# A change to a kernel

A Trainium2 kernel in raw Bass. Each change is traced through the code before it is run; then its result is given, and at the end why.

## The inputs

From the reference program:

~~~python
D_MODEL = 2048
BATCH = 1
SEQ = 256
DEPTH = 1
DEC_BATCH = 8
DEC_SEQ = 1
PAST_LEN = 2048
PAGE_SIZE = 128
HEAD_DIM = 64
N_HEADS_A = 16
N_KV_A = 2
G_A = N_HEADS_A // N_KV_A
N_HEADS_B = 16
D_A = N_HEADS_A * HEAD_DIM
D_B = N_HEADS_B * HEAD_DIM
D_MIX = D_A + D_B
D_IN = D_A + 2 * N_KV_A * HEAD_DIM + 3 * D_B
WINDOW_A = 128
DILATIONS = ((128, 1), (512, 4), (2048, 16))
WINDOW_B_MAX = 2048
ROT_DIM = HEAD_DIM // 4
ROPE_THETA = 500000.0
D_FF = 5632
CONV_W = 3
BLOCK = 128
EPS = 1e-6
NEG = -1e30
kernel_name = 'hymba_swa_sink_dilated_convffn_step'
_drawn_inputs = setup_inputs
def setup_inputs(seed: int = 0) -> dict:
    key = jax.random.key(seed)
    ks = jax.random.split(key, 24)
    def nrm(k, shape, scale):
        return jax.random.normal(k, shape, jnp.float32) * scale
    na = min(WINDOW_A, PAST_LEN)
    nbf = min(WINDOW_B_MAX, PAST_LEN)
    return {
        'x_prompt': nrm(ks[0], (BATCH, SEQ, D_MODEL), 1.0),
        'x_sample': nrm(ks[1], (DEC_BATCH, DEC_SEQ, D_MODEL), 1.0),
        'cache_a_k': nrm(ks[2], (DEPTH, DEC_BATCH, na, N_KV_A, HEAD_DIM), 1.0),
        'cache_a_v': nrm(ks[3], (DEPTH, DEC_BATCH, na, N_KV_A, HEAD_DIM), 1.0),
        'cache_b_k': nrm(ks[4], (DEPTH, DEC_BATCH, nbf, N_HEADS_B, HEAD_DIM), 1.0),
        'cache_b_v': nrm(ks[5], (DEPTH, DEC_BATCH, nbf, N_HEADS_B, HEAD_DIM), 1.0),
        'state_conv': nrm(ks[6], (DEPTH, DEC_BATCH, CONV_W - 1, D_FF), 1.0),
        'w_in': nrm(ks[7], (DEPTH, D_MODEL, D_IN), D_MODEL ** -0.5),
        'w_out': nrm(ks[8], (DEPTH, D_MIX, D_MODEL), D_MIX ** -0.5),
        'attn_sinks': nrm(ks[9], (DEPTH, N_KV_A, G_A), 0.5),
        'g_out_a': 1.0 + nrm(ks[10], (DEPTH, D_A), 0.05),
        'g_out_b': 1.0 + nrm(ks[11], (DEPTH, D_B), 0.05),
        'g_pre_mix': 1.0 + nrm(ks[12], (DEPTH, D_MODEL), 0.05),
        'g_post_mix': 1.0 + nrm(ks[13], (DEPTH, D_MODEL), 0.05),
        'g_pre_ffn': 1.0 + nrm(ks[14], (DEPTH, D_MODEL), 0.05),
        'g_post_ffn': 1.0 + nrm(ks[15], (DEPTH, D_MODEL), 0.05),
        'w_gate': nrm(ks[16], (DEPTH, D_MODEL, D_FF), D_MODEL ** -0.5),
        'w_up': nrm(ks[17], (DEPTH, D_MODEL, D_FF), D_MODEL ** -0.5),
        'conv_w': nrm(ks[18], (DEPTH, CONV_W, D_FF), CONV_W ** -0.5),
        'conv_b': nrm(ks[19], (DEPTH, D_FF), 0.02),
        'w_down': nrm(ks[20], (DEPTH, D_FF, D_MODEL), D_FF ** -0.5),
    }
def setup_inputs(seed=0):
    import zlib
    import numpy as np
    out = dict(_drawn_inputs(seed))
    spreads = {}
    factors = {'attn_sinks': 4.401, 'conv_b': 4.979}
    for name, (base, spread) in spreads.items():
        noise = np.random.default_rng([zlib.crc32(name.encode()), seed]).standard_normal(out[name].shape)
        drawn = base * np.exp(spread * noise) if base else spread * noise
        out[name] = __import__('jax').numpy.asarray(drawn.astype(out[name].dtype))
    for name, factor in factors.items():
        out[name] = (out[name] * factor).astype(out[name].dtype)
    return out
~~~

## The kernel

This version passes the check below. Parts that the changes do not touch are left out, as marked.

~~~python
from contextlib import ExitStack
import numpy as np
import concourse.bass as bass
from concourse import mybir
F32 = mybir.dt.float32
F32R = mybir.dt.float32r
ALU = mybir.AluOpType
ACT = mybir.ActivationFunctionType
AX = mybir.AxisListType
P = 128
D_MODEL, D_FF = 2048, 5632
HD, H_A, KV_A, H_B = 64, 16, 2, 16
SEQ, NDEC, PAST = 256, 8, 2048
TOK = SEQ + NDEC
ROW = 320
GROW = 288
STEP = 8
ROT, THETA, EPS = 16, 500000.0, 1e-6
SCALE = HD ** -0.5
WINDOW_A = 128
DILATIONS = ((128, 1), (512, 4), (2048, 16))
NEG = 1e30
MT = D_MODEL // P
OT = 8
# ... lines 25 to 41 left out
B_GU = B_OUTB + N_OUTB
B_DOWN = B_GU + N_GU
# ... lines 44 to 50 stand in the diff
C_SINK = 80
C_SROW = C_SINK + H_A
C_CW = C_SROW + 1
C_CB = C_CW + 3 * FT
C_ST = C_CB + FT
N_PAR = C_ST + FT * 16
T_COS, T_SIN, T_MA, T_MB, T_MD = 0, TOK, 2 * TOK, 2 * TOK + 384, 2 * TOK + 768
# ... lines 58 to 66 stand in the diff
PAIRS = 16
FIRST = 8
WARM = 12
X_PARTS = ((0, 2), (2, 4), (4, 8), (8, 12), (12, 16))
def part_in(n):
    return (n % 2, n // 2) if n < FIRST else (n // 4, n % 4)
def group_end(gi):
# ... lines 74 to 79 stand in the diff
    for gi in range(G_IN):
        add(group_end(gi), "evac", gi)
    for g in range(G_OUT):
        add(N_IN + 2 * g + 2, "evac", G_IN + g)
    add(4, "ss")
    add(5, "ss2")
# ... lines 86 to 91 stand in the diff
        add(n + 1, "R", p)
# ... lines 93 to 114 stand in the diff
    add(79, "NF", 1)
    for j in range(OT):
        add(54 + j, "G", 0, j, j + 1)
    for j in range(0, OT, 2):
        add(80 + j // 2, "G", 1, j, j + 2)
# ... lines 120 to 126 stand in the diff
    def __init__(self, eng, sem):
        self.eng, self.sem, self.n, self.at = eng, sem, 0, 0
    def do(self, ins):
        ins.then_inc(self.sem, 1)
        self.n += 1
        return self.n
    def need(self, n):
        self.eng.wait_ge(self.sem, self.at + n)
    def step(self, ins):
        self.need(self.do(ins))
    def loop(self, i, per):
        self.at, self.start, self.per = i * per, self.n, per
    def end(self, trips):
        assert self.n - self.start == self.per
        self.at = 0
        self.n = self.start + trips * self.per
def build(nc, d):
    ctx = ExitStack()
    with ctx:
        def sem(name):
            return ctx.enter_context(nc.semaphore(name))
        def sb(name, shape, dt=F32, into=ctx):
            return into.enter_context(nc.sbuf_tensor(name, shape, dt))
# ... lines 150 to 154 left out
        ident = sb("ident", [P, P])
        ones = sb("ones", [P, P])
# ... lines 157 to 164 left out
        yT = sb("yT", [P, MT, ROW])[:, :, 0:TOK]
        with ExitStack() as att:
            def sa(name, shape, dt=F32):
# ... lines 168 to 186 stand in the diff
            vnA = sa("vnA", [P, 2, P])
            oT1 = sa("oT1", [P, OT, TOK])
            sq4 = sa("sq4", [P, 4, TOK])
            part = sa("part", [P, 2, TOK])
            Sm = sa("Sm", [P, 4, 384])
            PT = sa("PT", [P, 2, 384])
# ... lines 193 to 199 stand in the diff
                KtA = sb("KtA", [P, NDEC, KA], F32, a2)
                VtA = sb("VtA", [65, 2, NDEC, P], F32, a2)
# ... lines 202 to 209 stand in the diff
                sqx = sb("sqx", [P, MT, TOK], F32, over)
            sb("align_g", [P, 16], F32, ffn)
            gg = sb("gg", [P, FT * 2 * GROW + 2 * STEP], F32R, ffn)
            steps = gg[:, 0:2 * (2 * GROW + STEP)].rearrange("p (k c) -> p k c", k=2)
# ... lines 214 to 220 left out
        def hidden(part, i):
            rows, k = (steps, slice(0, 2)) if isinstance(i, int) and i == 0 else (level, bass.ds(i * 2, 2))
            return rows[:, k, GROW * part:GROW * part + TOK]
        def hidden_tile(part, kt):
            rows = steps if isinstance(kt, int) and kt < 2 else level
            return rows[:, kt, GROW * part:GROW * part + TOK]
        U_dec = U[:, :, SEQ + 2:NU].rearrange("p k (s c) -> p k s c", c=3)
        def per_head(c):
            return small[:, c:c + 8].rearrange("p (t a b) -> p t a b", t=2, a=2)
        mn, ll, es, rl = (per_head(c) for c in (0, 16, 32, 48))
# ... lines 231 to 237 stand in the diff
        x_landed = [sem(f"x_landed{c}") for c in range(len(X_PARTS))]
        gains_landed, par_landed = sem("gains_landed"), sem("par_landed")
# ... lines 240 to 250 left out
        evac_done = sem("evac_done")
        misc_ready = sem("misc_ready")
        misc_free = sem("misc_free")
        scores_ready = sem("scores_ready")
# ... lines 255 to 263 left out
        q_zero = sem("q_zero")
# ... lines 265 to 279 stand in the diff
        rB_ready = sem("rB_ready")
        state_ready, u_ready, tap_ready, conv_ready = (sem(n) for n in ("state_ready", "u_ready", "tap_ready", "conv_ready"))
        u_kept = sem("u_kept")
        gelu_ready, up_taken, g_ready, gh_ready, gl_ready = (
            sem(n) for n in ("gelu_ready", "up_taken", "g_ready", "gh_ready", "gl_ready"))
# ... lines 285 to 352 left out
        def _(act):
# ... lines 354 to 362 left out
            def stage(kind, *a):
# ... lines 364 to 366 left out
                elif kind == "ss2":
                    act.wait_ge(misc_ready, misc(kind, *a) + 1)
                    act.wait_ge(const_ready, 1)
                    free_misc(nc.scalar.activation(rms[:], ps[:, B_M, 0:TOK], ACT.Sqrt, bias=eps[:],
                                                   scale=1.0 / (32 * D_MODEL)))
                elif kind == "vtr":
                    T, = a
                    act.wait_ge(misc_ready, misc(kind, *a) + 1)
                    if 2 <= T < 4:
                        act.wait_ge(pv_ready, vn_free(T))
                    if T == 4:
                        nc.scalar.copy(vnA[:], ps[:, B_M, 0:256].rearrange("p (b c) -> p b c", b=2)).then_inc(misc_free, 1)
                    else:
                        nc.scalar.copy(vn[:, T % 2], ps[:, B_M].rearrange("p (b c) -> p b c", b=2)).then_inc(misc_free, 1)
# ... lines 381 to 392 stand in the diff
                        hd = 2 * p + h
# ... lines 394 to 397 left out
                        nc.scalar.activation(Sm[:, hd % 4, P:384], Sm[:, hd % 4, P:384], ACT.Exp, scale=-1.0,
                                             bias=m[:, 1:2], accum_out=ll[:, p % 2, h, 1:2]).then_inc(exp_ready, 1)
# ... lines 400 to 413 left out
                elif kind == "aS":
                    act.wait_ge(a_min, 1)
                    nc.scalar.activation(aP[:], ps[:, B_M, 0:KA], ACT.Exp, scale=-1.0, bias=amn,
                                         accum_out=al).then_inc(misc_free, 1)
                    nc.scalar.activation(aes, aes, ACT.Exp).then_inc(a_exp, 1)
                elif kind == "aR":
                    act.wait_ge(misc_ready, misc(kind, *a) + 1)
                    line.do(nc.scalar.copy(aPT[0:65, 0:128], ps[0:65, B_M, 0:128]))
                    nc.scalar.copy(aPT[0:64, 128:256], ps[0:64, B_M, 128:256]).then_inc(misc_free, 1)
# ... lines 423 to 464 stand in the diff
                    nc.scalar.activation(rms[:], ps[:, B_M, 0:TOK], ACT.Sqrt, bias=eps[:],
# ... lines 466 to 471 stand in the diff
                        nc.scalar.activation(dst, oT[X][:, j], ACT.Copy,
                                             scale=par[:, C_GOUT + 8 * X + j:C_GOUT + 8 * X + j + 1]).then_inc(oh_ready, 1)
# ... lines 474 to 477 left out
            def high(c):
                act.wait_ge(x_landed[c], 16)
                for j in range(*X_PARTS[c]):
                    nc.scalar.activation(hh[:, j], xT[:, j], ACT.Copy,
                                         scale=par[:, C_GPM + j:C_GPM + j + 1]).then_inc(xh_ready, 1)
# ... lines 483 to 618 left out
        def _(dve):
# ... lines 620 to 627 left out
            def rotate(dst, src, n, scale):
                cos, sin = wide(tab[:, T_COS:T_COS + TOK], n), wide(tab[:, T_SIN:T_SIN + TOK], n)
                line.do(V.scalar_tensor_tensor(r1[:, 0:n], src, scale, cos, ALU.mult, ALU.mult))
                line.do(V.stream_shuffle(sh[:, 0:n], src, SWAP))
                if n == 1:
                    V.tensor_tensor(vT[:, 0], ps[:, 1, 0:TOK], rB[:], ALU.mult).then_inc(kv_taken, 1)
                line.need(line.n)
                line.step(V.scalar_tensor_tensor(sh[:, 0:n], sh[:, 0:n], scale, sin, ALU.mult, ALU.mult))
                return V.tensor_tensor(dst, r1[:, 0:n], sh[:, 0:n], ALU.add)
            def evac(gi):
                dve.wait_ge(weights_used, group_end(gi))
                b = 2 * (gi % 2)
                src = ps[:, b:b + 2, 0:TOK]
# ... lines 641 to 645 left out
                if kind == "kvA":
                    line.step(rotate(kA[:].unsqueeze(1), src[:, 0:1], 1, 1.0))
                    line.do(V.tensor_copy(kdup[0:64, 0], kA[0:64]))
                    line.do(V.tensor_copy(kdup[64:128, 0], kA[0:64]))
# ... lines 650 to 681 stand in the diff
                    evac(*a)
                elif kind == "ss2":
                    dve.wait_ge(misc_free, misc(kind, *a) + 1)
                    dve.wait_ge(misc_ready, misc(kind, *a) + 1)
# ... lines 686 to 733 left out
                elif kind == "aO":
                    dve.wait_ge(misc_ready, misc(kind, *a) + 1)
                    for kv in range(2):
                        for half in range(2):
                            for q in range(2):
                                h0 = 8 * kv + half
                                ins = V.tensor_copy(
                                    oT0[64 * half:64 * half + 64, 4 * kv:4 * kv + 4, SEQ + q:TOK:2],
                                    ps[64 * kv:64 * kv + 64, B_M, 144 * q:144 * q + P].rearrange(
                                        "p (j c) -> p j c", c=32)[:, :, h0:h0 + 7:2].rearrange("p j i -> p i j"))
                                if (kv, half, q) == (1, 1, 1):
# ... lines 745 to 760 stand in the diff
                elif kind == "G":
                    X, j0, j1 = a
                    for j in range(j0, j1):
                        V.tensor_tensor(oT[X][:, j], oT[X][:, j], rms[:], ALU.mult).then_inc(o_normed, 1)
                    for j in range(j0, j1):
                        dve.wait_ge(o_normed, OT * X + j + 1)
# ... lines 767 to 943 left out
        def _(pool):
            line = Line(pool, pool_line)
            G = nc.gpsimd
            def stage(kind, *a):
                if kind == "evac":
# ... lines 949 to 952 left out
                    if what == "kvA":
                        pool.wait_ge(evac_done, gi + 1)
                        G.dma_start(d["out_ka"], kA[:]).then_inc(other_stored, 16)
                        G.dma_start(d["out_va"], vT[:, 0]).then_inc(v_stored, 16)
                    elif what == "kB":
                        pool.wait_ge(evac_done, gi + 1)
                        G.dma_start(d["out_kb"][t], ks[:, t % 2]).then_inc(kv_stored[t % 2], 16)
                    elif what == "vB":
# ... lines 961 to 999 stand in the diff
                    G.dma_start(VtA[0:64], d["va"]).then_inc(VtA_landed, 16)
                    pool.wait_ge(misc_free, misc("vdec") + 1)
                    G.dma_start(VtA[64:65, 0], vdec[:]).then_inc(VtA_full, 16)
                    line.do(G.memset(VtA[64:65, 1], 0.0))
                    line.do(G.memset(aPT[64:65, P:256], 0.0))
                    pool.wait_ge(KtA_landed, 16)
# ... lines 1006 to 1022 stand in the diff
            def clear_squares():
                G.memset(sqa[:], 0.0).then_inc(ysq_used, 1)
            pool.wait_ge(misc_free, len(MISC))
            pool.wait_ge(par_landed, 16)
            clear_squares()
            with pool.Fori(0, G_OUT - 2) as i:
                pool.wait_ge(ysq_ready, i + 1)
                pool.wait_ge(ysq_used, i + 1)
                G.tensor_tensor(sqa[:], sqa[:], sq[:], ALU.add).then_inc(ysq_used, 1)
# ... lines 1032 to 1066 left out
        def _(pe):
# ... lines 1068 to 1097 left out
            def take_misc(kind, *a):
                n = misc(kind, *a)
                if n:
                    pe.wait_ge(misc_free, n)
            def stage(kind, *a):
                if kind == "ss":
# ... lines 1104 to 1106 left out
                        ins = quarter_sums(xsq, q)
                    ins.then_inc(misc_ready, 1)
# ... lines 1109 to 1121 stand in the diff
                    take_misc(kind, *a)
                    w = 2 if T < 4 else 1
# ... lines 1124 to 1131 left out
                elif kind == "S":
                    p, = a
                    t, m = p // 2 % 4, p % 2
                    pe.wait_ge(evac_done, GI[("qA" if p < 8 else "kB", t)] + 1)
                    if p:
                        pe.wait_ge(masked_ready, 2 * p)
                    if p > 1:
                        pe.wait_ge(o_taken, p - 1)
# ... lines 1140 to 1146 stand in the diff
                        nc.tensor.matmul(ps[:, B_S + h, P:384], q[:, P:SEQ], k[:, 0:SEQ], start=True,
                                         stop=True).then_inc(scores_ready, 1)
# ... lines 1149 to 1192 left out
                elif kind == "aV":
# ... lines 1194 to 1197 left out
                    for q in range(2):
                        for c in range(2):
                            for j in range(4):
                                ins = nc.tensor.matmul(ps[32 * j:32 * j + 32, B_M, P * q:P * q + P],
# ... lines 1202 to 1253 stand in the diff
                    nc.tensor.matmul(ps[:, 4, 0:P], ones[:], ones[:], start=True, stop=True)
# ... lines 1255 to 1442 left out
    tab = np.zeros((P, N_TAB), np.float32)
    q = np.arange(P)[:, None]
    def count(dist):
        return sum(((dist >= 0) & (dist <= w) & (dist % s == 0)).astype(int) for w, s in DILATIONS)
# ... lines 1447 to 1452 left out
    half = ROT // 2
# ... lines 1454 to 1468 left out
    return np.array(sorted(dist, reverse=True))
def kernel(**inputs):
# ... lines 1471 to 1473 left out
    asc = np.ascontiguousarray
# ... lines 1475 to 1477 left out
    arrays = {
        "x": asc(x.T.reshape(MT, P, TOK).transpose(1, 0, 2)),
        "ident": np.eye(P, dtype=np.float32),
        "tab": shape_tables(),
    }
# ... lines 1483 to 1490 left out
    ], axis=1))
# ... lines 1492 to 1497 left out
        arrays[n] = asc(w.transpose(3, 0, 2, 1, 4)).reshape(4 * G_FF, P, CH)
    w = v["w_down"][0].reshape(FT, P, 2, CH)
    arrays["w_down"] = asc(w.transpose(2, 0, 1, 3)).reshape(2 * FT, P, CH)
    k = v["cache_a_k"][0].reshape(NDEC, WINDOW_A, P).transpose(2, 0, 1)
    arrays["ka"] = asc(np.concatenate([k[:, :, 0:64], np.zeros((P, NDEC, 1), np.float32), k[:, :, 64:]], axis=2))
# ... lines 1503 to 1512 stand in the diff
    }
# ... lines 1514 to 1519 left out
    ka, va = r["out_ka"].T.reshape(TOK, KV_A, HD), r["out_va"].T.reshape(TOK, KV_A, HD)
    kb, vb = (r[n].transpose(3, 0, 2, 1).reshape(TOK, H_B, HD) for n in ("out_kb", "out_vb"))
# ... lines 1522 to 1533 left out
~~~

## The check

Each version is built for the chip and then run in the instruction-level simulator with its race detector on. The run must end, and the outputs must be finite and agree with the reference within bounds. A version can fail by a data race, a semaphore race, a deadlock, NaN or inf, wrong values, a read of memory that it has not written, or a refusal by the build. The simulator fills memory that was never written with NaN and refuses most reads of bytes that still belong to an earlier tile.

## Change 1, to the kernel above

~~~diff
--- before.py
+++ after.py
@@ -44,7 +44,9 @@
 KEYS_B = 320
 KB = KEYS_B + 1
 KA = WINDOW_A + 1
-KSPLIT_B = ((0, 128), (128, 256), (256, KB))
+PIECE = 4
+PIECES = HD // PIECE
+ON_DVE = 2
 KSPLIT_A = ((0, 65), (65, KA))
 C_GPM, C_GQM, C_GPF, C_GQF = 0, 16, 32, 48
 C_GOUT = 64
@@ -58,9 +60,9 @@
 N_TAB = T_MD + KB
 SWAP = list(range(8, 16)) + list(range(0, 8)) + list(range(16, 32))
 def groups_in():
-    order = [("kvA", 0, 4)] + [("qA", t, t) for t in range(4)]
+    order = [("kvA", 0, 4)] + [("qA", t, t) for t in range(4)] + [("qB", t, 5 + t) for t in range(4)]
     for t in range(4):
-        order += [("qB", t, 5 + t), ("kB", t, 9 + t), ("vB", t, 13 + t)]
+        order += [("kB", t, 9 + t), ("vB", t, 13 + t)]
     return order
 GROUPS = groups_in()
 GI = {(kind, t): gi for gi, (kind, t, _) in enumerate(GROUPS)}
@@ -74,6 +76,14 @@
     if gi < 2:
         return FIRST - 1 + gi
     return 4 * (gi + 1) if gi < G_IN else N_IN + 2 * (gi - G_IN + 1)
+K_STEPS = (26, 28, 31, 33, 35, 37, 39, 41)
+V_STEPS = (43, 46, 47, 50, 51, 54, 55, 58, 59, 62, 63, 66, 67, 70, 71, 72)
+K_SLOT = (0, 1, 2, 0, 1, 2, 0, 1)
+V_SLOT = (4, 5, 0, 1, 2, 3, 4, 5, 2, 3, 4, 5, 2, 3, 4, 5)
+def slot_use(slots, i):
+    return slots[:i + 1].count(slots[i])
+def slot_next(slots, i):
+    return slots.index(slots[i], i + 1) if slots[i] in slots[i + 1:] else None
 def make_plan():
     plan = {n: [] for n in range(-1, N_ATT + 1)}
     add = lambda n, *s: plan[n].append(s)
@@ -86,6 +96,9 @@
     add(8, "vtr", 4)
     add(9, "vdec")
     add(9, "aload")
+    for i, n in enumerate(V_STEPS):
+        add(n, "v", i)
+        add(n + 1, "va", i)
     for p in range(PAIRS):
         n = 9 + 4 * p
         add(n, "S", p)
@@ -93,22 +106,24 @@
         add(n + 2, "T", p, 0)
         add(n + 3, "T", p, 1)
         add(n + 5, "O", p)
-    add(22, "aS")
-    add(24, "aR")
-    add(26, "aV")
-    add(27, "aO")
+    add(21, "aS")
+    add(23, "aR")
+    add(24, "aV")
+    add(25, "aO")
     for t in range(4):
-        e = 12 * t + 32
-        add(e + 1, "vtr", t)
-        add(e + 2, "vdx", t)
-        if t == 3:
-            places = ((-3, -2, 0, 4, 5), (1, 3, 6, 8, 9))
-        else:
-            places = ((-3, -2, 0, 5, 7), (4, 6, 8, 9, 11))
-        for v, steps in enumerate(places):
-            for kind, at in zip(("qsel", "bS", "bR", "bV", "bO"), steps):
-                add(e + at, kind, 2 * t + v)
-    for X, q, n in ((0, 0, 28), (0, 1, 46), (1, 0, 59), (1, 1, 77)):
+        add(25 + 4 * t, "qsel", t)
+        add(45 + 8 * t, "vtr", t)
+        add(41 + 8 * t, "ksel", t)
+        add(45 + 8 * t, "vsel", t)
+    for u, n in enumerate(K_STEPS):
+        add(n, "bS", u)
+    add(42, "bP")
+    add(66, "bX")
+    add(67, "bE")
+    add(70, "bW")
+    add(74, "bF")
+    add(75, "bO")
+    for X, q, n in ((0, 0, 42), (0, 1, 46), (1, 0, 59), (1, 1, 77)):
         add(n, "sq", X, q)
         add(n + 1, "N", X, q)
     add(48, "NF", 0)
@@ -120,7 +135,7 @@
     return plan
 PLAN = make_plan()
 MISC = [s for n in sorted(PLAN) for s in PLAN[n]
-        if s[0] in ("ss", "ss2", "vtr", "vdx", "vdec", "aS", "aR", "aV", "aO", "bS", "bR", "bV", "bO", "N", "NF")]
+        if s[0] in ("ss", "ss2", "vtr", "vdec", "aS", "aR", "aV", "aO", "bX", "bW", "bO", "N", "NF") or s == ("bS", OT - 1)]
 def misc(kind, *args):
     return MISC.index((kind,) + args)
 class Line:
@@ -168,19 +183,27 @@
                 return sb(name, shape, dt, att)
             tab = sa("tab", [P, N_TAB])
             sb("align_o", [P, 40], F32, att)
+            with ExitStack() as over:
+                K0 = sb("K0", [P, NDEC, KEYS_B], F32, over)
             oBh = sa("oBh", [P, OT, ROW], F32R)[:, :, 0:TOK]
             with ExitStack() as over:
                 oT0 = sb("oT0", [P, OT, ROW], F32, over)[:, :, 0:TOK]
             oBl = sa("oBl", [P, OT, ROW], F32R)[:, :, 0:TOK]
-            qs = sa("qs", [P, 4, 2, TOK])
             ks = sa("ks", [P, 2, 2, TOK])
             vT = sa("vT", [P, 2, TOK])
             vn = sa("vn", [P, 2, 2, 256])
             vdec = sa("vdec", [NDEC, P])
-            v8 = sa("v8", [NDEC, 256])
-            Qsel = sa("Qsel", [P, 260])
+            with ExitStack() as over:
+                pm = sb("pm", [P, 2, PIECE - ON_DVE, KEYS_B], F32, over)
+                junk = sb("junk", [P, KEYS_B], F32, over)
+                oV = sb("oV", [P, HD], F32, over)
+                vS = sb("vS", [P, HD], F32, over)
+                oF = sb("oF", [P, P], F32, over)
+            Qsel = sa("Qsel", [P, OT, 260])
             QselA = sa("QselA", [P, 288])
-            pT = sa("pT", [P, 384])
+            QK = sa("QK", [P, P])
+            Vall = sa("Vall", [P, P])
+            sqd = sa("sqd", [P, 4, NDEC])
             oR = sa("oR", [P, 256])
             kA = sa("kA", [P, TOK])
             kdup = sa("kdup", [P, KV_A, TOK])
@@ -193,7 +216,7 @@
             r1 = sa("r1", [P, 2, TOK])
             sh = sa("sh", [P, 2, TOK])
             small = sa("small", [P, 128])
-            bP = sa("bP", [P, KB])
+            bP = sa("bP", [P, KEYS_B])
             with ExitStack() as a2:
                 xsq = sb("xsq", [P, MT, TOK], F32, a2)
             with ExitStack() as a2:
@@ -202,8 +225,11 @@
                 aP = sb("aP", [P, KA], F32, a2)
                 aPT = sb("aPT", [65, 256], F32, a2)
             with ExitStack() as a2:
-                Kt = sb("Kt", [P, NDEC, KB], F32, a2)
-                Vk = sb("Vk", [P, 3, NDEC, P], F32, a2)
+                K2 = sb("K2", [P, NDEC, KEYS_B], F32, a2)
+                sb("align_k", [P, 912], F32, a2)
+                K1 = sb("K1", [P, NDEC, KEYS_B], F32, a2)
+            Kt = (K0, K1, K2)
+            Vt = [k[:, PIECE * c:PIECE * c + PIECE] for k in Kt for c in range(2)]
         NU = SEQ + 2 + 3 * NDEC
         with ExitStack() as ffn:
             with ExitStack() as over:
@@ -231,7 +257,8 @@
         oT = (oT0, oT1)
         amn, al, aes, ari = (small[:, c:c + 1] for c in (74, 75, 76, 77))
         bmn, bl = (small[:, c:c + 1] for c in (78, 79))
-        bri = [small[:, c:c + 1] for c in (80, 81)]
+        bx, bm, bll, br = (small[:, c:c + 1] for c in (102, 103, 106, 107))
+        be, ber = small[:, 104:106], small[:, 108:110]
         sinkn = small[:, 82:82 + H_A + 1]
         ps = ctx.enter_context(nc.psum_tensor("ps", [P, 8, 512], F32))
         B_S, B_T, B_M = 4, 6, 7
@@ -265,15 +292,18 @@
         kv_stored = [sem(f"kv_stored{c}") for c in range(2)]
         v_stored = sem("v_stored")
         KtA_landed, VtA_landed, VtA_full = sem("KtA_landed"), sem("VtA_landed"), sem("VtA_full")
-        Kt_landed = sem("Kt_landed")
-        Vk_landed, Vk_full = sem("Vk_landed"), sem("Vk_full")
-        qsel_ready = sem("qsel_ready")
+        Kt_landed = [sem(f"Kt_landed{c}") for c in range(3)]
+        Vt_landed = [sem(f"Vt_landed{c}") for c in range(6)]
+        scores_added = sem("scores_added")
+        qsel_ready, ksel_ready, vsel_ready = sem("qsel_ready"), sem("ksel_ready"), sem("vsel_ready")
+        v_row, v_prod, v_sum = sem("v_row"), sem("v_prod"), sem("v_sum")
+        self_arg, self_exp, o_rows = sem("self_arg"), sem("self_exp"), sem("o_rows")
         norm_a = sem("norm_a")
         squares_ready = sem("squares_ready")
         o_normed, oh_ready, o1_ready, o2_ready = sem("o_normed"), sem("oh_ready"), sem("o1_ready"), sem("o2_ready")
         aq_ready = sem("aq_ready")
         a_min, a_exp, a_p, aV_done = sem("a_min"), sem("a_exp"), sem("a_p"), sem("aV_done")
-        b_exp, b_rec = sem("b_exp"), sem("b_rec")
+        b_exp = sem("b_exp")
         ysq_ready, ysq_used = sem("ysq_ready"), sem("ysq_used")
         x1_ready, h2h_ready, h2l_ready = sem("x1_ready"), sem("h2h_ready"), sem("h2l_ready")
         sum_ready = sem("sum_ready")
@@ -381,12 +411,6 @@
                 elif kind == "vdec":
                     act.wait_ge(misc_ready, misc(kind) + 1)
                     nc.scalar.copy(vdec[:], ps[0:NDEC, B_M, 0:P]).then_inc(misc_free, 1)
-                elif kind == "vdx":
-                    t, = a
-                    act.wait_ge(misc_ready, misc(kind, *a) + 1)
-                    if t:
-                        act.wait_ge(Vk_full, 16 * 2 * t)
-                    nc.scalar.copy(v8[:], ps[0:NDEC, B_M, 0:256]).then_inc(misc_free, 1)
                 elif kind == "S":
                     p, = a
                     for h in range(2):
@@ -423,42 +447,48 @@
                 elif kind == "aV":
                     act.wait_ge(misc_ready, misc(kind, *a) + 1)
                     nc.scalar.copy(oR[:], ps[:, B_M, 0:256]).then_inc(misc_free, 1)
-                elif kind == "bS":
-                    u, = a
-                    act.wait_ge(misc_free, misc(kind, *a) + 1)
-                    if u:
-                        act.wait_ge(misc_ready, misc("bR", u - 1) + 1)
+                elif kind == "bP":
+                    act.wait_ge(misc_free, misc("bS", OT - 1) + 1)
                     nc.scalar.activation(bP[:], bP[:], ACT.Exp, scale=-1.0, bias=bmn, accum_out=bl).then_inc(b_exp, 1)
-                elif kind == "bR":
-                    act.wait_ge(misc_ready, misc(kind, *a) + 1)
-                    line.do(nc.scalar.copy(pT[:, 0:256], ps[:, B_M, 0:256]))
-                    nc.scalar.copy(pT[0:65, 256:384], ps[0:65, B_M, 256:384]).then_inc(misc_free, 1)
-                elif kind == "bV":
-                    u, = a
-                    act.wait_ge(misc_ready, misc(kind, *a) + 1)
-                    act.wait_ge(b_rec, u + 1)
-                    nc.scalar.activation(oR[:], ps[:, B_M, 0:256], ACT.Copy, scale=bri[u % 2]).then_inc(misc_free, 1)
+                elif kind == "va":
+                    i, = a
+                    act.wait_ge(v_prod, i + 1)
+                    for k in range(PIECE - ON_DVE):
+                        x, d0 = pm[:, i % 2, k], PIECE * i + ON_DVE + k
+                        ins = nc.scalar.activation(x, x, ACT.Copy, accum_out=oV[:, d0:d0 + 1])
+                        if k + 1 < PIECE - ON_DVE:
+                            line.do(ins)
+                    ins.then_inc(v_sum, 1)
+                elif kind == "bE":
+                    act.wait_ge(self_arg, 1)
+                    nc.scalar.activation(be, be, ACT.Exp).then_inc(self_exp, 1)
                 elif kind == "bO":
-                    u, = a
                     act.wait_ge(misc_ready, misc(kind, *a) + 1)
                     for h in range(2):
-                        ins = nc.scalar.copy(
-                            oT1[64 * h:64 * h + 64, u, SEQ:TOK].rearrange("p (q j) -> p q j", q=2),
-                            ps[64 * h:64 * h + 64, B_M, 0:260].rearrange("p (q r) -> p q r", q=2)[:, :, h:h + 97:32])
-                        if h == 0:
-                            line.do(ins)
+                        half = slice(64 * h, 64 * h + 64)
+                        for q in range(2):
+                            ins = nc.scalar.copy(
+                                oT1[half, :, SEQ + 4 * q:SEQ + 4 * q + 4],
+                                ps[half, B_M, 0:P].rearrange("p (j u c) -> p u j c", j=4, u=OT)[:, :, :, 2 * q + h])
+                            if (h, q) != (1, 1):
+                                line.do(ins)
                     ins.then_inc(misc_free, 1)
                 elif kind == "sq":
                     X, q = a
                     act.wait_ge(o_taken, 8 * X + 4 * q + 4)
-                    act.wait_ge(misc_free, (misc("bO", 4 * q + 3) if X else misc("aO")) + 1)
+                    if (X, q) != (1, 0):
+                        act.wait_ge(misc_free, misc("bO" if X else "aO") + 1)
                     if (X, q) != (0, 0):
                         act.wait_ge(misc_ready, (misc("N", X, 0) if q else misc("N", 0, 1)) + 1)
-                    nc.scalar.activation(sq4[:], oT[X][:, 4 * q:4 * q + 4], ACT.Square).then_inc(squares_ready, 1)
+                    c = SEQ if (X, q) == (1, 0) else TOK
+                    if (X, q) == (1, 1):
+                        line.do(nc.scalar.activation(sqd[:], oT1[:, 0:4, SEQ:TOK], ACT.Square))
+                    nc.scalar.activation(sq4[:, :, 0:c], oT[X][:, 4 * q:4 * q + 4, 0:c], ACT.Square).then_inc(squares_ready, 1)
                 elif kind == "N":
                     X, q = a
                     act.wait_ge(misc_ready, misc(kind, *a) + 1)
-                    nc.scalar.copy(part[:, q], ps[:, B_M, 0:TOK]).then_inc(misc_free, 1)
+                    c = SEQ if (X, q) == (1, 0) else TOK
+                    nc.scalar.copy(part[:, q, 0:c], ps[:, B_M, 0:c]).then_inc(misc_free, 1)
                 elif kind == "NF":
                     X, = a
                     act.wait_ge(misc_ready, misc(kind, *a) + 1)
@@ -466,6 +496,9 @@
                                          scale=1.0 / (32 * OT * P)).then_inc(misc_free, 1)
                 elif kind == "G":
                     X, j0, j1 = a
+                    if (X, j0) == (0, 0):
+                        act.wait_ge(v_prod, 4)
+                        act.wait_ge(v_row, 4 * ON_DVE)
                     for j in range(j0, j1):
                         act.wait_ge(o_normed, OT * X + j + 1)
                         dst = hh[:, j] if X else oBh[:, j]
@@ -650,32 +683,33 @@
                     line.do(V.tensor_copy(kdup[0:64, 1], kA[64:128]))
                     V.tensor_copy(kdup[64:128, 1], kA[64:128]).then_inc(evac_done, 1)
                 elif kind == "qB":
-                    dve.wait_ge(scores_ready, 4 * t + 4)
-                    rotate(qs[:, t], src, 2, -SCALE).then_inc(evac_done, 1)
+                    rotate(oT1[:, 2 * t:2 * t + 2], src, 2, -SCALE).then_inc(evac_done, 1)
                 elif kind == "qA":
-                    line.step(rotate(qs[:, t], src, 2, -SCALE))
+                    line.step(rotate(oT0[:, 2 * t:2 * t + 2], src, 2, -SCALE))
                     kv = t // 2
                     if t == 0:
-                        dve.wait_ge(q_zero, 2)
+                        dve.wait_ge(q_zero, 1)
                     for half in range(2):
                         h0 = 8 * kv + 4 * (t % 2) + half
                         for q in range(2):
                             ins = V.tensor_copy(
                                 QselA[64 * kv:64 * kv + 64, 144 * q:144 * q + P].rearrange(
                                     "p (j c) -> p j c", c=32)[:, :, h0:h0 + 3:2].rearrange("p j i -> p i j"),
-                                qs[64 * half:64 * half + 64, t, :, SEQ + q:TOK:2])
+                                oT0[64 * half:64 * half + 64, 2 * t:2 * t + 2, SEQ + q:TOK:2])
                             if (half, q) != (1, 1):
                                 line.do(ins)
                     ins.then_inc(evac_done, 1)
                 elif kind == "kB":
                     if t >= 2:
                         dve.wait_ge(scores_ready, 16 + 4 * (t - 2) + 4)
-                        dve.wait_ge(qsel_ready, 3 * (2 * t - 2))
+                        dve.wait_ge(ksel_ready, 4 * (t - 1))
                         dve.wait_ge(kv_stored[t % 2], 16)
                     rotate(ks[:, t % 2], src, 2, 1.0).then_inc(evac_done, 1)
                 else:
                     dve.wait_ge(v_stored, 16 * (t + 1))
-                    dve.wait_ge(misc_ready, (misc("vdx", t - 1) if t else misc("vdec")) + 1)
+                    dve.wait_ge(misc_ready, (misc("vtr", t - 1) if t else misc("vdec")) + 1)
+                    if t:
+                        dve.wait_ge(vsel_ready, 4 * t)
                     V.tensor_tensor(vT[:], src, wide(rB[:]), ALU.mult).then_inc(evac_done, 1)
             def stage(kind, *a):
                 if kind == "evac":
@@ -745,16 +779,44 @@
                                     ins.then_inc(misc_free, 1)
                                 else:
                                     line.do(ins)
-                elif kind == "bS":
-                    u, = a
+                elif kind == "bP":
+                    dve.wait_ge(misc_ready, misc("bS", OT - 1) + 1)
+                    V.tensor_tensor_reduce(
+                        out=bP[:], in0=ps[:, B_M, 0:KEYS_B], in1=tab[:, T_MD:T_MD + KEYS_B], scale=1.0, scalar=NEG,
+                        op0=ALU.add, op1=ALU.min, accum_out=bmn).then_inc(misc_free, 1)
+                elif kind == "v":
+                    i, = a
+                    dve.wait_ge(b_exp, 1)
+                    dve.wait_ge(Vt_landed[V_SLOT[i]], 16 * slot_use(V_SLOT, i))
+                    for k in range(ON_DVE):
+                        d0 = PIECE * i + k
+                        if d0:
+                            dve.wait_ge(v_row, ON_DVE * i + k)
+                        V.tensor_tensor_reduce(
+                            out=junk[:], in0=Vt[V_SLOT[i]][:, k], in1=bP[:], scale=1.0, scalar=0.0,
+                            op0=ALU.mult, op1=ALU.add, accum_out=oV[:, d0:d0 + 1]).then_inc(v_row, 1)
+                elif kind == "bX":
                     dve.wait_ge(misc_ready, misc(kind, *a) + 1)
-                    if u:
-                        dve.wait_ge(b_exp, u)
-                    V.tensor_tensor_reduce(
-                        out=bP[:], in0=ps[:, B_M, 0:KB], in1=tab[:, T_MD:T_MD + KB], scale=1.0, scalar=NEG,
-                        op0=ALU.add, op1=ALU.min, accum_out=bmn).then_inc(misc_free, 1)
-                    dve.wait_ge(b_exp, u + 1)
-                    V.reciprocal(bri[u % 2], bl).then_inc(b_rec, 1)
+                    V.tensor_tensor(bx, ps[:, B_M, 0:1], tab[:, T_MD + KEYS_B:T_MD + KB], ALU.add).then_inc(misc_free, 1)
+                    dve.wait_ge(misc_free, misc(kind, *a) + 1)
+                    line.step(V.tensor_tensor(bm, bx, bmn, ALU.min))
+                    line.do(V.tensor_tensor(be[:, 0:1], bm, bmn, ALU.subtract))
+                    V.tensor_tensor(be[:, 1:2], bm, bx, ALU.subtract).then_inc(self_arg, 1)
+                elif kind == "bE":
+                    dve.wait_ge(self_exp, 1)
+                    line.step(V.scalar_tensor_tensor(bll, bl, be[:, 0:1], be[:, 1:2], ALU.mult, ALU.add))
+                    line.step(V.reciprocal(br, bll))
+                    line.step(V.tensor_scalar(ber, be, br, None, ALU.mult))
+                elif kind == "bW":
+                    dve.wait_ge(misc_ready, misc(kind, *a) + 1)
+                    V.tensor_scalar(vS[:], ps[:, B_M, 0:HD], ber[:, 1:2], None, ALU.mult).then_inc(misc_free, 1)
+                elif kind == "bF":
+                    dve.wait_ge(v_row, ON_DVE * PIECES)
+                    dve.wait_ge(v_sum, PIECES)
+                    dve.wait_ge(misc_free, misc("bW") + 1)
+                    for h in range(2):
+                        V.scalar_tensor_tensor(oF[:, HD * h:HD * h + HD], oV[:], ber[:, 0:1], vS[:],
+                                               ALU.mult, ALU.add).then_inc(o_rows, 1)
                 elif kind == "NF":
                     dve.wait_ge(misc_free, misc(kind, *a) + 1)
                     line.step(V.reciprocal(rms[:], rms[:]))
@@ -961,39 +1023,65 @@
                         pool.wait_ge(evac_done, gi + 1)
                         G.dma_start(d["out_vb"][t], vT[:]).then_inc(v_stored, 16)
                 elif kind == "qsel":
-                    u, = a
-                    t, v = u // 2, u % 2
-                    pool.wait_ge(Kt_landed, 16 * (u + 1))
+                    t, = a
+                    pool.wait_ge(evac_done, GI[("qB", t)] + 1)
+                    for u in (2 * t, 2 * t + 1):
+                        place = Qsel[:, u].rearrange("p (q r) -> p q r", q=2)
+                        q2 = oT1[:, u, SEQ:TOK].rearrange("p (q j) -> p q j", q=2)
+                        for h in range(2):
+                            G.tensor_copy(place[64 * h:64 * h + 64, :, 4 * u + h:4 * u + h + 97:32],
+                                          q2[64 * h:64 * h + 64]).then_inc(qsel_ready, 1)
+                            pool.wait_ge(qsel_ready, 2 * u + h + 1)
+                elif kind == "ksel":
+                    t, = a
                     pool.wait_ge(evac_done, GI[("kB", t)] + 1)
-                    if u:
-                        pool.wait_ge(qsel_ready, 3 * u)
-                    G.tensor_copy(Kt[:, :, KEYS_B], ks[:, t % 2, v, SEQ:TOK]).then_inc(qsel_ready, 1)
-                    place = Qsel[:].rearrange("p (q r) -> p q r", q=2)
-                    q2 = qs[:, t, v, SEQ:TOK].rearrange("p (q j) -> p q j", q=2)
-                    for h in range(2):
-                        pool.wait_ge(qsel_ready, 3 * u + 1 + h)
-                        G.tensor_copy(place[64 * h:64 * h + 64, :, h:h + 97:32],
-                                      q2[64 * h:64 * h + 64]).then_inc(qsel_ready, 1)
+                    for u in (2 * t, 2 * t + 1):
+                        for h in range(2):
+                            half = slice(64 * h, 64 * h + 64)
+                            G.tensor_tensor(row_columns(QK, u, h),
+                                            oT1[half, u, SEQ:TOK].rearrange("p (q j) -> p q j", q=2),
+                                            ks[half, t % 2, u % 2, SEQ:TOK].rearrange("p (q j) -> p q j", q=2),
+                                            ALU.mult).then_inc(ksel_ready, 1)
+                            pool.wait_ge(ksel_ready, 2 * u + h + 1)
+                elif kind == "vsel":
+                    t, = a
+                    pool.wait_ge(evac_done, GI[("vB", t)] + 1)
+                    for u in (2 * t, 2 * t + 1):
+                        for h in range(2):
+                            G.tensor_copy(row_columns(Vall, u, h),
+                                          vT[64 * h:64 * h + 64, u % 2, SEQ:TOK].rearrange(
+                                              "p (q j) -> p q j", q=2)).then_inc(vsel_ready, 1)
+                            pool.wait_ge(vsel_ready, 2 * u + h + 1)
                 elif kind == "bS":
                     u, = a
                     if u + 1 < OT:
-                        pool.wait_ge(misc_ready, misc(kind, *a) + 1)
-                        load_K(u + 1)
+                        pool.wait_ge(scores_added, u + 1)
+                    else:
+                        pool.wait_ge(misc_ready, misc(kind, u) + 1)
+                    nxt = slot_next(K_SLOT, u)
+                    if nxt is not None:
+                        load_K(nxt)
+                    else:
+                        for i, slot in enumerate(V_SLOT[0:6]):
+                            if slot // 2 == K_SLOT[u]:
+                                load_V(i)
                 elif kind == "aV":
                     pool.wait_ge(misc_ready, misc(kind, *a) + 1)
-                    load_K(0)
-                    load_V(0)
-                elif kind == "vdx":
-                    t, = a
-                    pool.wait_ge(misc_free, misc(kind, *a) + 1)
-                    load_vself(2 * t)
-                elif kind == "bV":
-                    u, = a
-                    if u + 1 < OT:
-                        pool.wait_ge(misc_ready, misc(kind, *a) + 1)
-                        load_V(u + 1)
-                        if u % 2 == 0:
-                            load_vself(u + 1)
+                    load_K(2)
+                elif kind == "v":
+                    i, = a
+                    pool.wait_ge(b_exp, 1)
+                    pool.wait_ge(Vt_landed[V_SLOT[i]], 16 * slot_use(V_SLOT, i))
+                    if i > 1:
+                        pool.wait_ge(v_sum, i - 1)
+                    G.tensor_tensor(pm[:, i % 2], Vt[V_SLOT[i]][:, ON_DVE:PIECE],
+                                    bP[:].unsqueeze(1).to_broadcast([P, PIECE - ON_DVE, KEYS_B]),
+                                    ALU.mult).then_inc(v_prod, 1)
+                    pool.wait_ge(v_prod, i + 1)
+                    nxt = slot_next(V_SLOT, i)
+                    if nxt is not None:
+                        pool.wait_ge(v_row, ON_DVE * (i + 1))
+                        load_V(nxt)
                 elif kind == "aload":
                     pool.wait_ge(misc_ready, misc("ss") + 1)
                     G.dma_start(KtA[:], d["ka"]).then_inc(KtA_landed, 16)
@@ -1006,17 +1094,18 @@
                     pool.wait_ge(evac_done, GI[("kvA", 0)] + 1)
                     line.need(line.n)
                     G.tensor_copy(KtA[:, :, 64], kA[:, SEQ:TOK]).then_inc(aq_ready, 1)
+                    load_K(0)
+                    load_K(1)
+            def row_columns(x, u, h):
+                return x[64 * h:64 * h + 64].rearrange("p (j r) -> p r j", j=4)[:, 4 * u + h:4 * u + h + 3:2]
             def load_K(u):
-                G.dma_start(Kt[:], d["kb"][u]).then_inc(Kt_landed, 16)
-            def load_V(u):
-                G.dma_start(Vk[:, 0:2], d["vb"][u, :, 0:2]).then_inc(Vk_landed, 16)
-                G.dma_start(Vk[0:64, 2], d["vb"][u, 0:64, 2]).then_inc(Vk_landed, 16)
-            def load_vself(u):
-                v = u % 2
-                G.dma_start(Vk[64:65, 2], v8[:, P * v:P * v + P]).then_inc(Vk_full, 16)
-            G.memset(Qsel[:], 0.0).then_inc(q_zero, 1)
+                G.dma_start(Kt[K_SLOT[u]][:], d["kb"][u]).then_inc(Kt_landed[K_SLOT[u]], 16)
+            def load_V(i):
+                G.dma_start(Vt[V_SLOT[i]], d["vb"][:, PIECE * i:PIECE * i + PIECE]).then_inc(Vt_landed[V_SLOT[i]], 16)
             G.memset(QselA[:], 0.0).then_inc(q_zero, 1)
-            pool.wait_ge(q_zero, 2)
+            for x in (Qsel, QK, Vall):
+                G.memset(x[:], 0.0).then_inc(q_zero, 1)
+            pool.wait_ge(q_zero, 4)
             for n in range(N_ATT + 1):
                 for s in PLAN[n]:
                     stage(*s)
@@ -1109,13 +1198,6 @@
                 elif kind == "ss2":
                     take_misc(kind, *a)
                     nc.tensor.matmul(ps[:, B_M, 0:TOK], ones[:], rms[:], start=True, stop=True).then_inc(misc_ready, 1)
-                elif kind == "vdx":
-                    t, = a
-                    pe.wait_ge(evac_done, GI[("vB", t)] + 1)
-                    take_misc(kind, *a)
-                    for m in range(2):
-                        ins = nc.tensor.transpose(ps[0:NDEC, B_M, P * m:P * m + P], vT[:, m, SEQ:TOK], ident[:])
-                    ins.then_inc(misc_ready, 1)
                 elif kind == "vtr":
                     T, = a
                     pe.wait_ge(evac_done, GI[("vB", T) if T < 4 else ("kvA", 0)] + 1)
@@ -1140,7 +1222,7 @@
                     qk = []
                     for h in range(2):
                         half = slice(64 * h, 64 * h + 64)
-                        qk.append((qs[half, t, m], kdup[half, t // 2] if p < 8 else ks[half, t % 2, m]))
+                        qk.append((oT[p // 8][half, p % 8], kdup[half, t // 2] if p < 8 else ks[half, t % 2, m]))
                     for h, (q, k) in enumerate(qk):
                         nc.tensor.matmul(ps[:, B_S + h, 0:P], q[:, 0:P], k[:, 0:P], start=True, stop=True)
                     for h, (q, k) in enumerate(qk):
@@ -1202,52 +1284,55 @@
                                                        aPT[:, P * c + 32 * j:P * c + 32 * j + 32],
                                                        VtA[:, c, 2 * j + q], start=c == 0, stop=c == 1)
                     ins.then_inc(misc_ready, 1)
-                elif kind in ("aO", "bO"):
+                elif kind == "aO":
                     take_misc(kind, *a)
                     for q in range(2):
                         ins = nc.tensor.transpose(ps[:, B_M, P * q:P * q + P], oR[:, P * q:P * q + P], ident[:])
                     ins.then_inc(misc_ready, 1)
                 elif kind == "bS":
                     u, = a
-                    pe.wait_ge(qsel_ready, 3 * (u + 1))
-                    take_misc(kind, *a)
+                    pe.wait_ge(qsel_ready, 2 * (u + 1))
+                    pe.wait_ge(Kt_landed[K_SLOT[u]], 16 * slot_use(K_SLOT, u))
+                    if u == 0:
+                        take_misc(kind, OT - 1)
                     for q in range(2):
                         for j in range(4):
-                            ins = nc.tensor.matmul(ps[32 * j:32 * j + 32, B_M, 0:KB],
-                                                   Qsel[:, P * q + 32 * j:P * q + 32 * j + 32],
-                                                   Kt[:, 4 * q + j], start=q == 0, stop=q == 1)
+                            ins = nc.tensor.matmul(ps[32 * j:32 * j + 32, B_M, 0:KEYS_B],
+                                                   Qsel[:, u, P * q + 32 * j:P * q + 32 * j + 32],
+                                                   Kt[K_SLOT[u]][:, 4 * q + j], start=u + q == 0, stop=(u, q) == (OT - 1, 1))
+                    ins.then_inc(misc_ready if u == OT - 1 else scores_added, 1)
+                elif kind == "bX":
+                    pe.wait_ge(ksel_ready, 16)
+                    take_misc(kind, *a)
+                    nc.tensor.matmul(ps[:, B_M, 0:1], QK[:], ones[:, 0:1], start=True, stop=True).then_inc(misc_ready, 1)
+                elif kind == "bW":
+                    pe.wait_ge(vsel_ready, 16)
+                    take_misc(kind, *a)
+                    for h in range(2):
+                        ins = nc.tensor.matmul(ps[:, B_M, 0:HD], Vall[:], ident[:, HD * h:HD * h + HD], start=h == 0, stop=h == 1)
                     ins.then_inc(misc_ready, 1)
-                elif kind == "bR":
-                    u, = a
-                    pe.wait_ge(b_exp, u + 1)
+                elif kind == "bO":
+                    pe.wait_ge(o_rows, 2)
                     take_misc(kind, *a)
-                    for c, (k0, k1) in enumerate(KSPLIT_B):
-                        ins = nc.tensor.transpose(ps[0:k1 - k0, B_M, P * c:P * c + P], bP[:, k0:k1], ident[:])
-                    ins.then_inc(misc_ready, 1)
-                elif kind == "bV":
-                    u, = a
-                    pe.wait_ge(Vk_landed, 32 * (u + 1))
-                    pe.wait_ge(Vk_full, 16 * (u + 1))
-                    take_misc(kind, *a)
-                    for q in range(2):
-                        for c, (k0, k1) in enumerate(KSPLIT_B):
-                            for j in range(4):
-                                ins = nc.tensor.matmul(ps[32 * j:32 * j + 32, B_M, P * q:P * q + P],
-                                                       pT[0:k1 - k0, P * c + 32 * j:P * c + 32 * j + 32],
-                                                       Vk[0:k1 - k0, c, 4 * q + j], start=c == 0, stop=c == 2)
-                    ins.then_inc(misc_ready, 1)
+                    nc.tensor.transpose(ps[:, B_M, 0:P], oF[:], ident[:]).then_inc(misc_ready, 1)
                 elif kind == "N":
                     X, q = a
                     pe.wait_ge(squares_ready, 2 * X + q + 1)
                     take_misc(kind, *a)
+                    c = SEQ if (X, q) == (1, 0) else TOK
                     for j in range(4):
-                        ins = nc.tensor.matmul(ps[32 * j:32 * j + 32, B_M, 0:TOK], ones[:, 0:32], sq4[:, j],
-                                               start=True, stop=True)
+                        ins = nc.tensor.matmul(ps[32 * j:32 * j + 32, B_M, 0:c], ones[:, 0:32], sq4[:, j, 0:c],
+                                               start=True, stop=(X, q) != (1, 1))
+                    if (X, q) == (1, 1):
+                        for j in range(4):
+                            ins = nc.tensor.matmul(ps[32 * j:32 * j + 32, B_M, SEQ:TOK], ones[:, 0:32], sqd[:, j],
+                                                   start=False, stop=True)
                     ins.then_inc(misc_ready, 1)
                 elif kind == "NF":
+                    X, = a
                     take_misc(kind, *a)
-                    for q in range(2):
-                        ins = nc.tensor.matmul(ps[:, B_M, 0:TOK], ones[:], part[:, q], start=q == 0, stop=q == 1)
+                    for q, c in ((1, TOK), (0, SEQ if X else TOK)):
+                        ins = nc.tensor.matmul(ps[:, B_M, 0:c], ones[:], part[:, q, 0:c], start=q == 1, stop=q == 0)
                     ins.then_inc(misc_ready, 1)
             def hold_clock(n):
                 for k in range(n):
@@ -1503,10 +1588,9 @@
     arrays["va"] = asc(v["cache_a_v"][0].reshape(NDEC, 2, 64, P).transpose(2, 1, 0, 3))
     rows = PAST - rows_b_dist()
     k = v["cache_b_k"][0][:, rows].reshape(NDEC, KEYS_B, OT, P).transpose(2, 3, 0, 1)
-    arrays["kb"] = asc(np.concatenate([k, np.zeros((OT, P, NDEC, 1), np.float32)], axis=3))
-    k = v["cache_b_v"][0][:, rows].reshape(NDEC, KEYS_B, OT, P)
-    k = np.concatenate([k, np.zeros((NDEC, 384 - KEYS_B, OT, P), np.float32)], axis=1)
-    arrays["vb"] = asc(k.reshape(NDEC, 3, P, OT, P).transpose(3, 2, 1, 0, 4))
+    arrays["kb"] = asc(k)
+    k = v["cache_b_v"][0][:, rows].reshape(2, 4, KEYS_B, OT, 2, HD)
+    arrays["vb"] = asc(k.transpose(1, 3, 0, 4, 5, 2)).reshape(P, HD, KEYS_B)
     outs = {
         "out_y": (P, MT, TOK), "out_ka": (P, TOK), "out_va": (P, TOK),
         "out_kb": (4, P, 2, TOK), "out_vb": (4, P, 2, TOK), "out_cp": (P, FT, 2), "out_cd": (P, FT * 2 * NDEC),
~~~

### Trace

1. The hunks, in order.
- Constants `PIECE = 4`, `PIECES = 16`, `ON_DVE = 2`. Groups become kvA 0, qA 1..4, qB 5..8, kB t at 9+2t, vB t at 10+2t.
- Slot tables `K_SLOT`, `V_SLOT`; new stages v, va, ksel, vsel, bP, bX, bE, bW, bF; one `MISC` entry for `("bS", 7)`.
- SBUF: overlays `K0`; `pm, junk, oV, vS, oF`; `K2, align_k, K1`. `Qsel` per u, new `QK`, `Vall`, `sqd`; `qs` removed. New `small` columns and semaphores.
- ACT: bP, va, bE, bO, narrowed sq and N, two waits in G.
- DVE: q goes to `oT0`/`oT1`; bP, v, bX, bE, bW, bF.
- Pool: qsel, ksel, vsel, the loads, the `pm` product, memsets.
- PE: bS accumulates over u in bank 7; bX, bW, bO, N, NF. Host layouts of `kb`, `vb`.

2. Overlay addresses, in floats per partition. A closed `over` stack leaves its bytes to the next allocations. `K0` is 8·320 = 2560 and covers `oBh` exactly. The second overlay is 1280+320+64+64+128 = 1856, inside `Qsel` (2080), so it reaches neither `QselA` nor `QK`. `KtA` 1032, `VtA` 2048, `aP` 129 and `aPT` 256 end near 3465. `K2` takes 0..2560 and `K1` starts at 2560+912 = 3472. With each start rounded up to 8 floats the end is 1032+2048+136+256 = 3472, touching but not overlapping. `xsq` (4224) overlaps both `K2` and `K1`. Growth, in part: `Qsel` +1820, `qs` −2112, the a2 region 6032 against 5640.

3. K loads. `load_K(0)` and `load_K(1)` sit in aload behind `misc_ready, misc("ss") + 1`, after PE has read `xsq`. `load_K(2)` covers `KtA` and `VtA` and waits for `misc_ready` of aV; matmuls complete in order, so aS is done too. `slot_next` gives 0→3, 1→4, 2→5, 3→6, 4→7, each behind `scores_added, u + 1`. PE waits 16, 16, 16, 32, 32, 32, 48, 48, with one DMA in flight per semaphore.

4. V loads. u=5 (slot 2) loads i=0,1 into slots 4,5; u=6 loads i=2,3; u=7 loads i=4,5 behind `misc_ready` of bS 7. Refills run 0→6, 1→7, 4→8, 5→9, 6→10, up to 11→15, behind `v_prod, i + 1` and `v_row, 2(i+1)`. Slots 0 and 1 are never refilled. ACT writes `oBh` only after `v_prod, 4` and `v_row, 8`, which cover i=0..3. The `K0` bytes are free by then.

5. Does `pm` meet `Qsel` readers? Pool v waits on `b_exp, 1`, which follows ACT bP, DVE bP and the bS 7 matmuls. DVE v has the same wait before `junk` and `oV`. `pm[:, i % 2]` is reused behind `v_sum, i - 1`, which is va i−2. `junk` writes chain through `v_row, 2i + k`. `oV` columns 4i, 4i+1 come from DVE and 4i+2, 4i+3 from ACT; bF waits for 32 and 16.

6. Bank 7 order. `MISC` runs ss, ss2, vtr4, vdec, aS, aR, aV, aO, bS7, N00(43), vtr0(45), N01, NF0, vtr1, N10, vtr2, bX(66), vtr3(69), bW(70), bO(75), N11, NF1. bS 0 takes the bank after aO is freed. No entry lies between steps 26 and 41, so the open group is undisturbed. `start` holds only for u=q=0, once per quadrant j. bS7 is freed once, by DVE bP at step 42. DVE bX, bW and ACT bO each free once. Each increment needs the preceding entry, so one order exists.

7. Deadlock? qsel t at 25+4t needs group 5+t, ending at 24+4t. bS u at 26, 28, 31, 33, 35, 37, 39, 41 needs qsel u//2 at 25, 25, 29, 29, 33, 33, 37, 37. ksel t (41+8t) follows kB end 40+8t, and vsel and vtr (45+8t) follow 44+8t. S p=8+2t at 41+8t also follows kB. vB evac t at 44+8t needs vsel t−1 at 37+8t. kB t=2 at 56 needs `ksel_ready` 4 from step 41. G at 54 needs v 3 (step 50). Pool v 0 needs `b_exp` from step 42. Every wait points backward in the plan.

8. q now lives in the output buffers, so who overwrites it?
- aO writes `oT0[..., SEQ:TOK]` on DVE at 25. The last reader there is the `QselA` copy of qA 3, whose `evac_done` precedes aS if that stage waits on it; the aS lines on PE are left out.
- PE S reads only `q[:, 0:SEQ]`. O p writes tile p after its scores; those lines are left out.
- bO writes `oT1[:, :, SEQ:TOK]` after bF, bE and bX, and bX waits for `ksel_ready, 16`, which follows all qsel reads.
- The dropped `scores_ready` wait in qB guarded the shared `qs`; `oT1` has no earlier reader.
- S p≥8 waits for kB t, a later `evac_done` count than qB t.

9. Values. Column 128q+32j+c of `Qsel[u]` holds a query at (q=0, c=4u+h) and, since the view offset is 130, at (q=1, c=4u+h+2). Row 32j+4u+2q+h is batch 4q+j, head 2u+h. The view's top index is 130+29+96 = 255, inside the q=1 range. Host `vb` orders (j, u, q, h), matching. `row_columns` gives r=4u+h+2q, and bO reads c=2q+h from half h of the doubled `oF`. bW sums both identity halves, selecting the row's own head. The merge: `be` = exp(bm−bmn), exp(bm−bx), `bll = bl·be0 + be1`, correct for negated scores; the mask column `T_MD + KEYS_B` is added as before.

10. Norms. N(1,0) fills `part[:, 0, 0:SEQ]` only. N(1,1) adds `sqd` with `start=False` onto columns just written in the same quadrant, whose bits are set. NF starts with q=1 over TOK, then adds q=0 over SEQ for X=1. The decode columns count all eight tiles once. `sqd` is written just before the instruction that raises `squares_ready` on the same ACT queue, the same pairing as the two aR copies, and it reads `oT1` behind `misc_free` of bO.

11. Same-engine neighbours. In bX, `bm` is stepped. `be[:, 0:1]` is written under `line.do` one instruction before `self_arg`. The Trainium skill, "SBUF — State Buffer" aside, states in "PSUM — Partial Sum Buffer" that the ScalarE and VectorE queues are strict FIFO, which is the order this relies on. bE steps all three, so `ber` is settled before bW and bF. bF waits on `misc_free` of bW for `vS`. `bmn` is ordered before bX by DVE's `b_exp` wait. Pool chains each selection copy through its own semaphore; memsets finish at `q_zero, 4`, and DVE's `q_zero, 1` is the first memset, `QselA`. In ksel both inputs start on the same half, and Pool touches no PSUM. `small` columns 102..109 clear `sinkn` (82..98).

12. No fault follows from the printed lines. The riskiest new access is `oBh` written over `K0`, closed by the `v_prod, 4` and `v_row` waits in G; next come the `K1` placement, which has no slack if starts round to 8 floats, and `pm` over `Qsel`, closed by `b_exp`. A remaining fault would most likely be a race in left-out lines. The forecast is a pass.

Verdict before the run: it passes the check (chance of passing: 62 in 100).

### Result

The version failed with a data race.

~~~text
RaceCondition: Single-core race (core 0)
WRITE(gg) without proper synchronization with prior op READ(vT) that updates v_stored to 80, but this WRITE only waited on v_stored >= 64. The prior op is SDMA packets on SWDGE queue 0 (qPoolDynamic) engines 0,1,2,3,4,5,6,7,8,9,10,11,12,13,14,15 (#36 on engine 0).
Prior Instruction I-3111 :  PL DMACopy wait:S[evac_done]>=17 out=[dt.float32@out_vb_set+202752:[[528, 128], [1, 528]]] in=[dt.float32@vT_set:[[528, 128], [1, 528]]] queue=qPoolDynamic mode=Copy oob_is_err=True cce_op=AluOpType.bypass single_packet=False ant_dge_precooked=False  update:S[v_stored]+=16
Current Instruction I-2735 : DVE TensorTensor out=[dt.float32r@gg_set:R[DVE_tmp_2748][[25360, 128], [576, 2], [1, 264]]] in=[dt.float32@up_set:[[528, 128], [1, 528]], dt.float32@gg_set:R[DVE_tmp_2742][[25360, 128], [576, 2], [1, 264]]] op=AluOpType.subtract  update:S[gl_ready]++1
~~~

## Trying a fix

DVE's subtraction into `gg` may overwrite `vT` while Pool's DMA into `out_vb`, issued behind `evac_done` 17, still reads it. That store brings `v_stored` to 80; DVE's last wait, in evac of vB 3, is for 16·4 = 64. Formerly `load_vself` and `load_V` issued later on the same queue, and PE's waits for them implied the store's reads were over. Change 1 drops `load_vself`; its last refill, `load_V(15)`, follows v 11 at step 66, before the store at step 68. It still covers the `ks` store of step 64. A repair can be a wait for 80 before any FFN write. `bF` at step 74 is suitable: `o_rows`, the bO transpose and its copy carry the order to PE and ACT, and the final `misc_free` count to Pool.

~~~diff
--- before.py
+++ after.py
@@ -812,4 +812,5 @@
                     V.tensor_scalar(vS[:], ps[:, B_M, 0:HD], ber[:, 1:2], None, ALU.mult).then_inc(misc_free, 1)
                 elif kind == "bF":
+                    dve.wait_ge(v_stored, 16 * 5)
                     dve.wait_ge(v_row, ON_DVE * PIECES)
                     dve.wait_ge(v_sum, PIECES)
~~~

The five stores give exactly 80, so the count is reachable and the whole last read of `vT` precedes `bF` and everything ordered after it. Pool issues the store at step 68 behind DVE's evac, and nothing before it needs `bF` at step 74, so no cycle forms. No space changes. The remaining risk is a second hidden race, likely in left-out FFN writes over the moved attention buffers, or wrong values after the race. Chance of passing: 85 in 100.

The patched version passed the check.

The run confirms that observing `v_stored` at 80 in `bF` removes the race with no deadlock and no second fault; the patched version was not run on a chip. The patch cures the fault and keeps all of change 1. It gives up only the overlap of the last `out_vb` store with `bF`, with what stands behind it on DVE, and with what depends on these. A later wait, just before `gg` first reaches `vT`, would likely do, but those lines are left out. The try's "before any FFN write" therefore asks for more than the rule does: only writes over the bytes of `vT` must wait.

## Why change 1 failed

The Trainium skill, "DMA: Bandwidth & Descriptors", gives the rule: a DMA's source may be overwritten once its own completion is observed, or that of a later DMA on the same queue and engines. Before the change `load_V(7)` at step 72, whose first DMA spans 128 partitions as the store does, served as that later DMA. A chip has no ordering here either and could corrupt `out_vb[3]`, though many steps intervene (not run).

The trace in hindsight. No step visited the hand-over from `att` to `ffn`. Step 2 measured only overlays inside `att`, although `gg` and `vT` are both printed. Step 1 listed "the loads" but never what left with `load_vself` and the old `load_V`. Step 4 counted refills "up to 11→15" without placing the last at step 66, and step 7 put the vB evacuation at "44+8t", 68 for t=3. Setting these side by side and counting `v_stored` to its final value would have raised the fault.

Step 12's "No fault follows from the printed lines" therefore passed over a likely one. Step 11 took "strict FIFO" as completion order, which the cited page states only for matmuls. Step 10 closed `sqd` on a likeness to the aR copies. The patched version keeps both pairings and passes, which settles nothing for the chip. The counts in steps 2, 4 and 9 recount correctly.

To carry over. When a change removes or moves forward the last waited-for DMAs on a queue, count each store semaphore to its final value. Check that something waits for that value, or for a later DMA on the same queue and engines, before anything writes over the store's source bytes, a later overlay included.
